# A change to a kernel

A Trainium2 kernel in Tile. Each change is traced through the code before it is run; then its result is given, and at the end why.

## The inputs

From the reference program:

~~~python
D_MODEL = 2048
BATCH = 1
SEQ = 256
DEPTH = 1
ATTN_HEADS = 8
HEAD_DIM = 128
ATTN_WIDTH = ATTN_HEADS * HEAD_DIM
CONV_WIDTH = D_MODEL // 2
CONV_K = 3
MOBA_BLOCK = 256
MOBA_TOP_K = 3
QUERY_CHUNK = 64
D_FF = 4 * D_MODEL
PLE_DIM = 256
RMS_EPS = 1e-6
IN_SIZES = (ATTN_WIDTH, ATTN_WIDTH, ATTN_WIDTH, CONV_WIDTH, CONV_WIDTH, CONV_WIDTH, D_MODEL, D_MODEL)
IN_COLS = sum(IN_SIZES)
kernel_name = 'hybrid_moba_shortconv_block'
_drawn_inputs = setup_inputs
def setup_inputs(seed: int = 0) -> dict:
    key = jax.random.key(seed)
    ks = jax.random.split(key, 16)
    f32 = jnp.float32
    def nrm(k, shape, scale):
        return jax.random.normal(k, shape, f32) * scale
    def gain(k, shape):
        return 1.0 + 0.05 * jax.random.normal(k, shape, f32)
    return {
        'x': nrm(ks[0], (BATCH, SEQ, D_MODEL), 1.0),
        'p': nrm(ks[1], (DEPTH, BATCH, SEQ, PLE_DIM), 1.0),
        'g_mix': gain(ks[2], (DEPTH, D_MODEL)),
        'w_in': nrm(ks[3], (DEPTH, D_MODEL, IN_COLS), D_MODEL ** -0.5),
        'g_q': gain(ks[4], (DEPTH, HEAD_DIM)),
        'g_k': gain(ks[5], (DEPTH, HEAD_DIM)),
        'w_conv': nrm(ks[6], (DEPTH, CONV_K, CONV_WIDTH), CONV_K ** -0.5),
        'w_attn_out': nrm(ks[7], (DEPTH, ATTN_WIDTH, D_MODEL), ATTN_WIDTH ** -0.5),
        'w_conv_out': nrm(ks[8], (DEPTH, CONV_WIDTH, D_MODEL), CONV_WIDTH ** -0.5),
        'w_o': nrm(ks[9], (DEPTH, D_MODEL, D_MODEL), D_MODEL ** -0.5),
        'g_mlp': gain(ks[10], (DEPTH, D_MODEL)),
        'w_up': nrm(ks[11], (DEPTH, D_MODEL, D_FF), D_MODEL ** -0.5),
        'w_down': nrm(ks[12], (DEPTH, D_FF, D_MODEL), D_FF ** -0.5),
        'g_ple': gain(ks[13], (DEPTH, D_MODEL)),
        'w_ple_gate': nrm(ks[14], (DEPTH, D_MODEL, D_MODEL), D_MODEL ** -0.5),
        'w_ple_proj': nrm(ks[15], (DEPTH, PLE_DIM, D_MODEL), PLE_DIM ** -0.5),
    }
def setup_inputs(seed=0):
    import zlib
    import numpy as np
    out = dict(_drawn_inputs(seed))
    spreads = {}
    factors = {'g_q': 8.0, 'g_k': 8.0, 'g_ple': 23.076}
    for name, (base, spread) in spreads.items():
        noise = np.random.default_rng([zlib.crc32(name.encode()), seed]).standard_normal(out[name].shape)
        drawn = base * np.exp(spread * noise) if base else spread * noise
        out[name] = __import__('jax').numpy.asarray(drawn.astype(out[name].dtype))
    for name, factor in factors.items():
        out[name] = (out[name] * factor).astype(out[name].dtype)
    return out
~~~

## The kernel

This version passes the check below. Parts that the changes do not touch are left out, as marked.

~~~python
from contextlib import ExitStack
import concourse.bass as bass
import concourse.tile as tile
from concourse import mybir
from concourse.masks import make_causal_mask, make_identity
from concourse._compat import with_exitstack
F32 = mybir.dt.float32
F32R = mybir.dt.float32r
BF16 = mybir.dt.bfloat16
AF = mybir.ActivationFunctionType
ALU = mybir.AluOpType
AX = mybir.AxisListType
PSUM = bass.MemoryType.PSUM
N_SLOT = 44
N_PART = 17
P = 128
S = 256
D = 2048
NT = S // P
HEADS = 8
HD = 128
CW = 512
KU = 4
UNIT = 2048
HALF = UNIT // 2
EPS = 1e-6
SCALE = HD ** -0.5
MASKED = -3.0e38
G_MIX, G_MLP, G_PLE, G_Q, G_K, W_CONV = 0, 16, 32, 48, 49, 50
N_VEC = W_CONV + 24
@with_exitstack
def hybrid_block_kernel(ctx: ExitStack, tc: tile.TileContext, ins: dict, out: bass.AP):
    nc = tc.nc
    const = ctx.enter_context(tc.tile_pool(name="const", bufs=1))
    wp = ctx.enter_context(tc.tile_pool(name="wp", bufs=N_PART))
    bp = ctx.enter_context(tc.tile_pool(name="bp", bufs=N_SLOT))
    sm = ctx.enter_context(tc.tile_pool(name="sm", bufs=2))
    pp = ctx.enter_context(tc.tile_pool(name="pp", bufs=1, space=PSUM))
    dram = ctx.enter_context(tc.tile_pool(name="dram", bufs=1, space=bass.MemoryType.DRAM))
    def slot(shape, dtype, name):
        return bp.tile(shape, dtype, tag="slot", name=name)
    banks = {"acc": [0, 1, 2, 3, 4, 5], "tr": [6, 7]}
    def psum(kind, shape, name):
        i = banks[kind].pop(0)
        banks[kind].append(i)
        return pp.tile(shape, F32, tag=f"b{i}", name=name)
    def bank(name):
        return psum("acc", [P, CW], name)
    ordered = [False]
    last_split = {}
    def behind(ins):
        prev = last_split[ins.ins.engine]
        order = mybir.DependencyInfo(mybir.DependencyClass.NoSync, mybir.DependencyReason.DATA)
        tc.add_manual_dep(ins.ins, prev, order, reason="behind")
    def inorder(ins):
        return tc.keep_in_program_order(ins) if ordered[0] else ins
    def act(*args, **kw):
        return inorder(nc.scalar.activation(*args, **kw))
    def mm(*args, **kw):
        return inorder(nc.tensor.matmul(*args, **kw))
    ordered_loads = [True]
    def load(*args):
        dma = nc.sync.dma_start(*args)
        return tc.keep_in_program_order(dma) if ordered[0] or ordered_loads[0] else dma
    class vec_ops:
        def __getattr__(self, name):
            return lambda *args, **kw: inorder(getattr(nc.vector, name)(*args, **kw))
    dve = vec_ops()
    vec = const.tile([P, N_VEC], F32, name="vec")
    nc.scalar.dma_start(vec, ins["vec"])
    zero = const.tile([P, CW], BF16, name="zero")
    dve.memset(zero, 0.0)
    idle = psum("tr", [P, CW], "idle")
    for _ in range(9):
        mm(idle, zero[:, :P], zero, start=True, stop=True)
    half = const.tile([P, 8], F32, name="half")
    dve.memset(half, -0.5)
    warm = const.tile([P, 8], F32, name="warm")
    act(warm, half, AF.Copy)
    ident = const.tile([P, P], F32, name="ident")
    make_identity(nc, ident)
    ones = const.tile([P, P], F32, name="ones")
# ... lines 83 to 87 left out
    def col(i):
        return vec[:, i:i + 1]
    def rsqrt_mean(dst, sumsq, n, k):
        dve.tensor_scalar(dst, sumsq, 1.0 / n, EPS, op0=ALU.mult, op1=ALU.add)
        nc.gpsimd.tensor_tensor(dst, dst, half[:, :k], op=ALU.pow)
    def high(hi, src):
        act(hi, src, AF.Copy)
    def low(lo, src, hi):
        dve.tensor_sub(lo, src, hi.bitcast(F32))
    def split(hi, lo, src, gain=None):
        if gain is None:
            pair = act(hi, src, AF.Copy), dve.tensor_sub(lo, src, hi.bitcast(F32))
            last_split.update((i.ins.engine, i.ins.name) for i in pair)
        else:
            act(hi, src, AF.Copy, scale=gain)
            dve.scalar_tensor_tensor(lo, src, gain, hi.bitcast(F32), op0=ALU.mult, op1=ALU.subtract)
    def xsplit(xs, k, src, gain=None, room=None):
        x = slot([P, 2, S], F32R, "x") if room is None else room
        split(x[:, 0, :], x[:, 1, :], src, gain)
        xs[k] = x
    def room(name):
        return wp.tile([P, HALF], F32R, tag="room", name=name)
    pending = []
    def run_pending(n):
        for _ in range(min(n, len(pending))):
            pending.pop(0)()
    def split_half(raw, step=HALF, between=None):
        hi = room("w_hi")
        lo = room("w_lo")
        for i in range(0, HALF, step):
            if between:
                between(i // step)
            split(hi[:, i:i + step], lo[:, i:i + step], raw[:, i:i + step])
        return hi, lo
    def load_unit(w):
        raw = wp.tile([P, UNIT], F32, tag="raw", name="raw", bufs=4)
        load(raw, w)
        return [split_half(raw[:, h * HALF:(h + 1) * HALF]) for h in range(2)]
    def load_half(w):
        raw = wp.tile([P, HALF], F32, tag="raw", name="raw", bufs=4)
        load(raw, w)
        return split_half(raw)
    def load_rows(w):
        raw = wp.tile([P, UNIT], F32, tag="raw", name="raw", bufs=4)
        load(raw.rearrange("p (n f) -> p n f", n=4), w.rearrange("n p f -> p n f"))
        src = raw.rearrange("p (n k m) -> p k n m", n=4, k=KU)
        halves = []
        for h in range(2):
            hi = room("w_hi")
            lo = room("w_lo")
            view = [t.rearrange("p (k n m) -> p k n m", n=4, k=2) for t in (hi, lo)]
            for j in range(2):
                split(view[0][:, j], view[1][:, j], src[:, 2 * h + j])
            halves.append((hi, lo))
        return halves
    def rows(units, xs, name, pops=1):
        nu = len(units)
        ps = [bank(f"ps_{name}_{t}") for t in range(NT)]
        for u, unit in enumerate(units):
            wt = unit()
            for j in range(KU):
                k = KU * u + j
                hi, lo = (p[:, (j % 2) * CW:(j % 2 + 1) * CW] for p in wt[j // 2])
                for t in range(NT):
                    xh, xl = (xs[k][:, i, t * P:(t + 1) * P] for i in range(2))
                    mm(ps[t], xh, hi, start=k == 0, stop=False)
                    mm(ps[t], xh, lo, start=False, stop=False)
                    mm(ps[t], xl, hi, start=False, stop=k == KU * nu - 1)
            run_pending(pops)
        return ps
    def qkv(c, loader=load_unit):
        return [lambda u=u: loader(ins["w_qkv"][c, u]) for u in range(4)]
    def tiles(wname, n, us=range(4)):
        w = ins[wname]
        return [lambda u=u: load_rows(w[n:n + 4, :, u * CW:(u + 1) * CW]) for u in us]
    def tile_of(wt, part, i):
        return wt[i // 8][part][:, (i % 8) * P:(i % 8 + 1) * P]
    def cols(wt, xs, name, at=0, nk=16, flush=None, ps=None):
        ps = bank(f"ps_{name}") if ps is None else ps
        def high(k):
            mm(ps, tile_of(wt, 0, at + k), xs[k].rearrange("p a s -> p (a s)"), start=k == 0, stop=k == nk - 1)
        for k in range(nk - 1):
            if k == flush:
                run_pending(len(pending))
            high(k)
        for k in range(nk):
            mm(ps[:, S:], tile_of(wt, 1, at + k), xs[k][:, 0, :], start=False, stop=False)
        high(nk - 1)
        return ps
    def summed(wt, xs, name, at=0, nk=16):
        ps = bank(f"ps_{name}")
        for k in range(nk):
            for part, i in ((0, 0), (0, 1), (1, 0)):
                mm(ps[:, :S], tile_of(wt, part, at + k), xs[k][:, i, :], start=(k, part, i) == (0, 0, 0), stop=k == nk - 1 and part == 1)
        return ps
    def total(dst, ps):
        act(dst, ps[:, S:], AF.Copy)
        dve.tensor_add(dst, ps[:, :S], dst)
    def temp(name):
        return sm.tile([P, S], F32, tag="temp", name=name, bufs=14)
    def square_sum(ss, i, src):
        if i == 0:
            act(ss, src, AF.Square)
        else:
            sq = slot([P, 2, S], F32, "sq")
            act(sq, src, AF.Square)
            dve.tensor_add(ss, ss, sq)
    def rstd_columns(ss, name, n=2):
        ps = psum("tr", [P, NT], f"ps_ss_{name}")
        for t in range(NT):
            for i in range(n):
                mm(ps[:, t:t + 1], ss[:, i, t * P:(t + 1) * P], ones[:, 0:1], start=i == 0, stop=i == n - 1)
        rstd = const.tile([P, NT], F32, name=f"rstd_{name}")
        rsqrt_mean(rstd, ps, D, NT)
        return rstd
    def one_part(ss):
        dve.tensor_add(ss[:, 0, :], ss[:, 0, :], ss[:, 1, :])
    def rstd_diag(rstd, name):
        diag = slot([P, NT, P], F32, f"diag_{name}")
        for t in range(NT):
            dve.tensor_scalar_mul(diag[:, t, :], ident, rstd[:, t:t + 1])
        return diag
    def rstd_rows(diag, name, tag="rstd_row"):
        ps = psum("tr", [P, S], f"ps_rstd_{name}")
        mm(ps, ones, diag.rearrange("p t s -> p (t s)"), start=True, stop=True)
        row = const.tile([P, S], F32, tag=tag, name=f"rstd_row_{name}")
        act(row, ps, AF.Copy)
        return row
    xT, st0, xraw = {}, {}, {}
    ss0 = slot([P, 2, S], F32, "ss0")
    def load_x(u, k=None):
        if u not in xraw:
            xraw[u] = slot([P, 2, S], F32, f"x_{u}")
        src = ins["xT"][u].rearrange("p (k s) -> p k s", s=S)
        if k is None:
            load(xraw[u], src)
        else:
            load(xraw[u][:, k, :], src[:, k, :])
    def first_chunks(chunks, names):
        ps = [[bank(f"ps_{name}_{t}") for t in range(NT)] for name in names]
        wt, raw = {}, {}
        ordered[0] = True
        def load_w(k, c):
            raw[k, c] = slot([P, CW], F32, "raw_first")
            load(raw[k, c], ins["w_qkv"][chunks[c], k // KU][:, k % KU * CW:(k % KU + 1) * CW])
        def product(c, k):
            hi, lo = (p[:, k % 2 * CW:(k % 2 + 1) * CW] for p in wt[c, k // 2])
            for i, w in ((0, hi), (0, lo), (1, hi)):
                for t in range(NT):
                    mm(ps[c][t], xT[k][:, i, t * P:(t + 1) * P], w, start=k == 0 and (i, w) == (0, hi), stop=k == 15 and i == 1)
        def parts(c, k):
            if k % 2 == 0:
                wt[c, k // 2] = room("w_hi"), room("w_lo")
            return [p[:, k % 2 * CW:(k % 2 + 1) * CW] for p in wt[c, k // 2]]
        def load_k(k):
            if k == 0:
                load_w(0, 0)
                load_x(0, 0)
                load_w(0, 1)
                load_w(0, 2)
                load_x(0, 1)
            elif k < 16:
                for c in range(3):
                    load_w(k, c)
                if k % 2 == 1 and k < 15:
                    load_x(k // 2 + 1)
# ... lines 254 to 286 left out
    def tokens(ps, name):
        parts = []
        for t in range(NT):
            raw = slot([P, CW], F32, f"{name}_{t}")
            act(raw, ps[t], AF.Copy, scale=st0["col"][:, t:t + 1])
            parts.append(raw)
        return parts
    def qk_evac(ps, name):
        parts = tokens(ps, name)
        ssq = sm.tile([P, NT, 4], F32, tag="ssqh", name=f"ssq_{name}")
        for t in range(NT):
            junk = sm.tile([P, HD], F32, tag="junk", name="junk", bufs=1)
            for h in range(4):
                act(junk, parts[t][:, h * HD:(h + 1) * HD], AF.Square, accum_out=ssq[:, t, h:h + 1])
        rinv = sm.tile([P, NT, 4, 1], F32, tag="rinvh", name=f"rinv_{name}")
# ... lines 302 to 309 left out
        return rows_out
    def turn_out(dst, src, room=None):
        blocks = slot(src.shape, F32, "blocks") if room is None else room
        dve.transpose(blocks, src)
        nc.gpsimd.dma_start(dst, blocks if len(dst.shape) == 2 else blocks.rearrange("t (h c) -> t h c", c=S))
    def turn_in(dst, src):
        blocks = src.rearrange("(a i) (n b j) -> b i n a j", i=32, b=4, j=32)
        for b in range(4):
            nc.gpsimd.dma_start(dst[b * 32:(b + 1) * 32].rearrange("i n (a j) -> i n a j", j=32), blocks[b])
    def turned_room(name, tokens=S, columns=CW):
        return dram.tile([tokens, columns], F32, name=name)
    attnT, heads = {}, {}
    def head(h):
        c = h // 4
        o = (h % 4) * HD
        st = {}
        def fetch():
            st["qk"] = slot([P, 2, S], F32, f"qkT_{h}")
            for i, src in enumerate((qs[c], ks[c])):
                turn_in(st["qk"][:, i:i + 1, :], src[:, o:o + HD])
        def scores():
# ... lines 331 to 338 left out
            nmax = sm.tile([P, NT], F32, tag="nmax", name=f"nmax_{h}")
            den = sm.tile([P, NT], F32, tag="den", name=f"den_{h}")
# ... lines 341 to 350 left out
        def values():
            pT = st["pT"]
            ps = psum("tr", [P, S], f"ps_o_{h}")
            mm(ps, vs[c][0][:, o:o + HD], pT[:, 0:2, :], start=True, stop=False)
            mm(ps[:, P:], vs[c][1][:, o:o + HD], pT[:, 2, :], start=False, stop=True)
            xsplit(attnT, h, ps)
# ... lines 357 to 380 left out
    def conv(j):
        u, cb = (t[:, j % 2, :] for t in turned_c[j // 2])
        y = temp("y")
        behind(act(y, u, AF.Copy, scale=col(W_CONV + 16 + j)))
        for d, w in ((1, 8), (2, 0)):
            behind(dve.scalar_tensor_tensor(y[:, d:], u[:, :S - d], col(W_CONV + w + j), y[:, d:], op0=ALU.mult, op1=ALU.add))
        behind(dve.tensor_mul(y, y, cb))
        xsplit(convT, j, y)
    def turned_tiles(parts, name, room=None):
        out = dram.tile([2, S, S], F32, name=f"turned_{name}")
        for t in range(NT):
            turn_out(out[:, t * P:(t + 1) * P, :].rearrange("h t c -> t h c"), parts[t])
        halves = []
        for i in range(2):
            halves.append(slot([P, 2, S], F32, f"{name}_{i}") if room is None else room[:, 2 * i:2 * i + 2, :])
            turn_in(halves[i], out[i])
        return halves
    for q in range(2):
        u = tokens(rows(tiles("w_in", 8 + 4 * q), xT, f"cc_{q}"), f"u_{q}")
        ps = rows(tiles("w_in", 16 + 4 * q), xT, f"cx_{q}")
        for t in range(NT):
            dve.scalar_tensor_tensor(u[t], ps[t], st0["col"][:, t:t + 1], u[t], op0=ALU.mult, op1=ALU.mult)
        u = turned_tiles(u, f"uT_{q}", wp.tile([P, 4, S], F32, tag="room", name="uT"))
        cb = tokens(rows(tiles("w_in", 4 * q), xT, f"cb_{q}"), f"cb_{q}")
        for i, pair in enumerate(zip(u, turned_tiles(cb, f"cbT_{q}"))):
            turned_c[2 * q + i] = pair
    pending.extend([none] * 10)
    for j in range(4, 8):
        pending.extend((lambda j=j: conv(j), none))
    def transposed(n, src, done):
        ps = psum("tr", [P, 2, S], f"tr_{n}")
        for i in range(2):
            o = (n + i) % 4 * P
            for t in range(NT):
                nc.tensor.transpose(ps[:, i, t * P:(t + 1) * P], src[t][:, o:o + P], ident)
        done(n, ps)
    mT, m_raw = {}, {}
    def split_m(n, src):
        room = wp.tile([P, 2, 2, S], F32R, tag="room", name="x_m") if n < 4 else None
        for i in range(2):
            xsplit(mT, n + i, src[i], room=None if room is None else room[:, i])
    def fetch_m(n, src):
        m_raw[n] = [temp(f"m_{n + i}") for i in range(2)]
        for i in range(2):
            o = (n + i) % 4 * P
            turn_in(m_raw[n][i].unsqueeze(1), src[:, o:o + P])
    for c in range(4):
        gates = []
# ... lines 429 to 435 left out
        for i, xs in enumerate((attnT, convT)):
# ... lines 437 to 452 left out
    def add_to_r(n, src):
        dst = r[n // 2][:, n % 2, :]
        for i in range(2):
            dve.tensor_add(dst, src[:, i * S:(i + 1) * S], dst)
# ... lines 457 to 461 left out
    r_kept = [dram.tile([P, 2, S], F32, tag=f"r{u}", name=f"r_kept_{u}") for u in range(8)]
    for n in range(16):
        add_to_r(n, cols(load_unit(ins["w_o"][n]), mT, f"o_{n}", flush=12))
        xsplit(hT, n, r[n // 2][:, n % 2, :], col(G_MLP + n))
        if n % 2 == 1:
            square_sum(ss1, n // 2, r[n // 2])
            if n == 15:
                one_part(ss1)
            nc.gpsimd.dma_start(r_kept[n // 2], r[n // 2])
    LEAD = 6
    N_GROUP, GROUP = 8, 3
    N_BOTH = N_GROUP * GROUP
    hP = {}
    uT, u_raw, wS, sums, wU, evac = {}, {}, {}, {}, {}, {}
    banks["acc"], banks["tr"] = [4, 5, 6], [2, 3]
    prod = {}
    units = [("up", i) for i in range(64)] + [("dn", (3, n)) for n in range(8, 16)]
    NU = len(units)
    units += [("pg", (n, n + 1, h)) for h in (1, 0) for n in range(0, LEAD, 2)]
    gates = {}
    items = []
    for i in range(N_GROUP):
        for side in ((0, 1), (1, 0))[i % 2]:
            items += [(side, j) for j in range(GROUP * i, GROUP * (i + 1))]
    items += [(0, j) for j in range(N_BOTH, 32)]
    first_of, last_of, seen, run = set(), set(), set(), []
    for a, b in zip([None] + items, items):
        if a is None or a[0] != b[0]:
            first_of.add(b)
            if a:
                last_of.add(a)
    FIRST = 5
    PAUSES = 4
    staged = {g: [] for g in range(-2, NU + 4)}
    g, pauses = FIRST - 1, 0
    for a in items[:-1]:
        g = max(g + 1, 2 * a[1] + 3)
        if a in first_of and pauses < PAUSES and items.index(a) > 2 * GROUP:
            pauses += 1
            g += 1
        if a[1] >= N_BOTH:
            left = len(items) - 1 - items.index(a)
            g = max(g, NU - 4 - 2 * left)
        staged[g] = [(a, x) for x in range(4)]
    assert g < NU - 3
    staged[NU - 3], staged[NU - 2] = [[(items[-1], x) for x in xs] for xs in ((0, 1), (2, 3))]
    def gate_part(n, wt, ks, first):
        ps = gates[n]
        def high_part(k):
            mm(ps, wt[0][:, k % 8 * P:(k % 8 + 1) * P], hP[k].rearrange("p a s -> p (a s)"), start=first and k == ks[0], stop=not first and k == ks[-1])
        last = 2 if first else 1
        for k in ks[:-last]:
            high_part(k)
        for k in ks:
            mm(ps[:, S:], wt[1][:, k % 8 * P:(k % 8 + 1) * P], hP[k][:, 0, :], start=False, stop=False)
        for k in ks[-last:]:
            high_part(k)
    def load_raw(g):
        if g < len(units) and g not in wU:
            kind, i = units[g]
            wU[g] = [wp.tile([P, UNIT], F32, tag="raw", name="raw", bufs=4)]
            if kind == "pg":
                for k, n in enumerate(i[:2]):
                    load(wU[g][0][:, k * HALF:(k + 1) * HALF], ins["w_ple_gate"][n][:, i[2] * HALF:(i[2] + 1) * HALF])
            else:
                load(wU[g][0], ins["w_up"][i] if kind == "up" else ins["w_down"][16 * i[0] + i[1]])
    def half_tiles(name):
        return tuple(room(f"{name}_{t}") for t in ("hi", "lo"))
    def unit_half(g, h):
        if g >= len(units):
            return (lambda: None,) * 2
        raw = wU[g][0][:, h * HALF:(h + 1) * HALF]
        hi, lo = half_tiles("w")
        wU[g].append((hi, lo))
        return lambda: high(hi, raw), lambda: low(lo, raw, hi)
    def load_pair(a):
        side, j = a
        q, k, n0 = j // 8, 2 * (j % 8), 8 * side
        raw = wp.tile([P, 4, CW], F32, tag="raw", name="raw_s", bufs=4)
        for i, (n, d) in enumerate(((0, 0), (4, 1), (4, 0), (0, 1))):
            n += 16 * q + n0
            src = ins["w_down"][n:n + 4, :, (k + d) * P:(k + d + 1) * P]
            load(raw[:, i, :].rearrange("p (n m) -> p n m", n=4), src.rearrange("n p m -> p n m"))
        wS[a] = {"raw": raw}
    def sum_u(j):
        a11, a12, a21, a22 = (u_raw[2 * j + k][:, t * P:(t + 1) * P] for t in range(2) for k in range(2))
        s = slot([P, 4, P], F32, "s_raw")
        dve.tensor_add(s[:, 0, :], a21, a22)
        dve.tensor_sub(s[:, 1, :], s[:, 0, :], a11)
        dve.tensor_sub(s[:, 2, :], a11, a21)
        dve.tensor_sub(s[:, 3, :], a12, s[:, 1, :])
        return s
    def evacuated(ps, name, scale=None):
        st = slot([P, CW], F32, name)
        if scale is None:
            act(st, ps, AF.Copy)
        else:
            act(st, ps, AF.Copy, scale=scale)
        return st
    def keep(w, names, hi, lo):
        for i, name in enumerate(names):
            w[name] = hi[:, i * CW:(i + 1) * CW], lo[:, i * CW:(i + 1) * CW]
    def make(a, xs, between):
        w, j = wS[a], a[1]
        raw = w["raw"]
        flat = "p a f -> p (a f)"
        if 0 in xs:
            new = j not in sums
            if new:
                s = sum_u(j)
                sums[j] = tuple(slot([P, 4, P], F32R, f"s_{i}") for i in range(2))
            sh, sl = sums[j]
            for i in range(4):
                w[f"S{i + 1}"] = sh[:, i, :], sl[:, i, :]
            hi, lo = half_tiles("b")
            keep(w, ("B11", "B22"), hi, lo)
            src = raw[:, 0:2, :].rearrange(flat)
            high(hi, src)
            if new:
                high(sh, s)
            low(lo, src, hi)
            b21 = w["B21"] = tuple(slot([P, CW], F32R, f"b21_{n}") for n in range(2))
            between()
            high(b21[0], raw[:, 3, :])
            dve.tensor_sub(raw[:, 0:3:2, :], raw[:, 0:2, :], raw[:, 2:3, :].to_broadcast([P, 2, CW]))
            dve.tensor_add(raw[:, 1, :], raw[:, 1, :], raw[:, 0, :])
            low(b21[1], raw[:, 3, :], b21[0])
            if new:
                low(sl, s, sh)
            hi, lo = half_tiles("t13")
            keep(w, ("T1", "T3"), hi, lo)
            src = raw[:, 0:3:2, :]
            view = [t.rearrange("p (a f) -> p a f", a=2) for t in (hi, lo)]
            high(view[0], src)
            w["t24"] = lambda: dve.tensor_sub(raw[:, 3, :], raw[:, 1, :], raw[:, 3, :])
            if 3 in xs:
                w.pop("t24")()
            low(view[1], src, view[0])
        else:
            between()
        if 3 in xs:
            if "t24" in w:
                w.pop("t24")()
            hi, lo = half_tiles("t24")
            keep(w, ("T2", "T4"), hi, lo)
            src = raw[:, 1:4:2, :]
            view = [t.rearrange("p (a f) -> p a f", a=2) for t in (hi, lo)]
            high(view[0], src)
            low(view[1], src, view[0])
    PRODUCTS = ((("P1", "A11", "B11", 0, 3), ("P3", "S4", "B22", 0, 3)),
                (("P5", "S1", "T1", 0, 3), ("P7", "S3", "T3", 0, 2)),
                (("P7", "S3", "T3", 2, 3), ("P2", "A12", "B21", 0, 3)),
                (("P6", "S2", "T2", 0, 3), ("P4", "A22", "T4", 0, 3)))
    NAMES = ("P1", "P5", "P3", "P7", "P2", "P6", "P4")
    def products(a, x):
        j = a[1]
        for name, left, b, n0, n1 in PRODUCTS[x]:
            if a in first_of and n0 == 0:
                prod[name] = pp.tile([P, CW], F32, tag=f"b{int(name[1]) - 1}", name=name)
            if left[0] == "A":
                at = slice((int(left[1]) - 1) * P, int(left[1]) * P)
                xs = [uT[2 * j + int(left[2]) - 1][:, h, at] for h in range(2)]
            else:
                xs = wS[a][left]
            for n in range(n0, n1):
                mm(prod[name], xs[n == 2], wS[a][b][n == 1], start=a in first_of and n == 0, stop=(a in last_of or a == items[-1]) and n == 2)
    parts = {(side, name): dram.tile([P, CW], F32, tag=f"part_{side}_{name}", name=f"part_{side}_{name}") for side in range(2) for name in NAMES}
    stored = set()
    def store(side, name):
        st = evacuated(prod[name], "part")
        how = {"accum_op": ALU.add} if (side, name) in stored else {}
        stored.add((side, name))
        nc.gpsimd.dma_start(parts[side, name], st, **how)
    def scaled(dst, src, by, plus):
        dve.scalar_tensor_tensor(dst, src, by, plus, op0=ALU.mult, op1=ALU.add)
    summed_parts, turned_parts = {}, {}
    def fetch_parts(side):
        a, b = summed_parts[side] = [wp.tile([P, 4, CW], F32, tag="raw", name="raw_p", bufs=4) for _ in range(2)]
        for t, names in ((a, NAMES[:4]), (b, NAMES[4:])):
            for i, name in enumerate(names):
                load(t[:, i, :], parts[side, name])
    def sum_parts(side):
        a, b = summed_parts[side]
        (p1, p5, p3, p7), (p2, p6, p4, z) = ([t[:, i, :] for i in range(4)] for t in (a, b))
        act(z, p1, AF.Copy, scale=up0)
        act(p1, p1, AF.Copy, scale=up1)
        scaled(p2, p2, up0, z)
        scaled(z, p5, down0, z)
        scaled(p3, p3, up0, z)
        scaled(p7, p7, up1, p1)
        scaled(p7, p6, up1, p7)
        scaled(p3, p6, up0, p3)
        scaled(p4, p4, down1, p7)
        scaled(p5, p5, down1, p7)
        summed_parts[side] = ((p2, p3), (p4, p5))
    def turn_parts(side):
        for h in range(2):
            room = turned_parts[side, h] = dram.tile([2, S, S], F32, name=f"turned_s_{side}_{h}")
            for t in range(NT):
                turn_out(room[:, t * P:(t + 1) * P, :].rearrange("h t c -> t h c"), summed_parts[side][t][h])
    def add_parts(side):
        for u in range(4 * side, 4 * side + 4):
            st = slot([P, 2, S], F32, "part_in")
            turn_in(st, turned_parts[side, u % 4 // 2][u % 2])
            nc.gpsimd.dma_start(r_kept[u], st, accum_op=ALU.add)
    def up_sum(k, st):
        a = u_raw[k] = temp("a")
        dve.tensor_add(a, st[:, :S], st[:, S:])
    def up_high(k):
        act(u_raw[k], u_raw[k], AF.Relu)
        act(u_raw[k], u_raw[k], AF.Square)
        if k % 2 == 0 and k < 2 * N_BOTH:
            uT[k] = sm.tile([P, 2, P], F32R, tag="temp", name="x_first", bufs=14)
        else:
            uT[k] = slot([P, 2, S], F32R, "x")
        high(uT[k][:, 0, :], u_raw[k][:, :uT[k].shape[2]])
    def up_low(k):
        low(uT[k][:, 1, :], u_raw[k][:, :uT[k].shape[2]], uT[k][:, 0, :])
    def enter_high(n):
        hP[n] = slot([P, 2, S], F32R, "x")
        act(hP[n][:, 0, :], r[n // 2][:, n % 2, :], AF.Copy, scale=col(G_PLE + n))
    def enter_low(n):
        x = hP[n]
        dve.scalar_tensor_tensor(x[:, 1, :], r[n // 2][:, n % 2, :], col(G_PLE + n), x[:, 0, :].bitcast(F32), op0=ALU.mult, op1=ALU.subtract)
    squares = {}
    def square(u):
        squares[u] = slot([P, 2, S], F32, "sq") if squares else ss2
        act(squares[u], r[u], AF.Square)
    def add_square(u):
        if squares[u] is not ss2:
            dve.tensor_add(ss2, ss2, squares[u])
    def dn_done(q, n, st):
        y = temp("y_dn")
        dve.tensor_add(y, st[:, :S], st[:, S:])
        dve.tensor_mul(y, y, row1)
        to = r[n // 2][:, n % 2, :]
        if n < 12:
            nc.gpsimd.dma_start(to, y, accum_op=ALU.add)
        else:
            dve.tensor_add(to, to, y)
    def load_r(u):
        r[u] = slot([P, 2, S], F32, f"r_{u}")
        nc.gpsimd.dma_start(r[u], r_kept[u])
    fetching = {NU - 12: 0, NU - 10: 1}
    summing = {NU - 11: 0, NU - 9: 1}
    for g in range(2):
        load_raw(g)
        for h in range(2):
            for work in unit_half(g, h):
                work()
    load_raw(2)
    made = 1
    ended = None
    for g in range(NU):
        kind, i = units[g]
        ordered[0] = g > 1
        if g in (5, 7):
            banks["acc"] = [7, 5] if g == 5 else [7]
        reach = 1 if FIRST <= g < NU - 7 else 2
        load_raw(g + reach + 1)
        for a, x in staged[g + 1 if g >= 1 else g]:
            if x == 0:
                load_pair(a)
        if g in fetching:
            fetch_parts(fetching[g])
        for u in {NU - 7: (4, 5, 6, 7), NU - 5: (0, 1), NU - 4: (2, 3)}.get(g, ()):
            load_r(u)
        if g == NU - 3:
            ss2 = slot([P, 2, S], F32, "ss2")
        if g == NU - 2:
            praw = slot([P, 2, S], F32, "p")
            load(praw, ins["pT"].rearrange("p (k s) -> p k s", s=S))
        xs = hT if kind == "up" else {k: uT[16 * i[0] + k] for k in range(16)}
        ps = cols(wU[g][1:], xs, f"{kind}_{g}")
        if g == 0:
            rstd1 = rstd_columns(ss1, "mlp", 1)
            scales = const.tile([P, 2 * NT], F32, name="scales")
            dve.tensor_mul(scales[:, :NT], rstd1, rstd1)
            dve.tensor_scalar_mul(scales[:, NT:], scales[:, :NT], -1.0)
            up0, up1, down0, down1 = (scales[:, t:t + 1] for t in range(2 * NT))
        if g == 1:
            row1 = rstd_rows(rstd_diag(scales, "mlp"), "mlp")
        done = [n for n in range(g) if n in evac] if g > 1 else []
        ups = [units[n][1] for n in done if units[n][0] == "up"]
        for n in done:
            if units[n][0] == "up":
                up_sum(units[n][1], evac.pop(n))
        halves = []
        while made < g + reach:
            made += 1
            load_raw(made)
            halves += [(made, 0), (made, 1)]
        early = halves if staged[g] else halves[:1]
        for h in early:
            on_act, on_dve = unit_half(*h)
            on_act()
            on_dve()
        for k in ups:
            up_high(k)
        for k in ups:
            up_low(k)
        for n in done:
            if units[n][0] == "dn":
                dn_done(*units[n][1], evac.pop(n))
        if ended is not None:
            for name in NAMES:
                store(ended[0], name)
            ended = None
        taken = []
        def take():
            if not taken:
                taken.append(evacuated(ps, kind))
        late = kind == "up" and i == 63
        if staged[g]:
            a = staged[g][0][0]
            make(a, [x for _, x in staged[g]], (lambda: None) if g == NU - 1 else take)
        for h in halves[len(early):]:
            for work in unit_half(*h):
                work()
        if g in summing:
            sum_parts(summing[g])
            turn_parts(summing[g])
            add_parts(summing[g])
        entering = {NU - 2: (8, 9), NU - 1: (10, 11, 12, 13, 14)}.get(g, ())
        for n in entering:
            enter_high(n)
            if n % 2 == 1:
                square(n // 2)
        if g == NU - 1:
            p1 = [evacuated(prod["P1"], "p1", by) for by in (up0, up1)]
        for n in entering:
            enter_low(n)
        if g == NU - 1:
            d, e = (slot([P, CW], F32, n) for n in "de")
            scaled(d, prod["P5"], down0, p1[0])
            scaled(e, prod["P3"], up0, d)
        take()
        evac[g] = taken[0]
        if late:
            up_sum(i, evac.pop(g))
            up_high(i)
            up_low(i)
        for a, x in staged[g - 1]:
            products(a, x)
            if a in last_of and x == 3:
                ended = a
    half_of = {(n, h): (NU + n // 2 + (1 - h) * LEAD // 2, n % 2) for n in range(LEAD) for h in range(2)}
    def half_gate(n, h):
        g, i = half_of[n, h]
        if h == 1:
            gates[n] = bank(f"ps_pg_{n}")
        gate_part(n, wU[g][1 + i], range(8 * h, 8 * h + 8), h == 1)
    def prepare(n, h):
        g, i = half_of[n, h]
        if i == 0 and g not in wU:
            load_raw(g)
        return unit_half(g, i)
    def split_gate(n, h):
        for work in prepare(n, h):
            work()
    turned = {}
    def turn(n, m):
        transposed(n, m, lambda n, ps: turned.update({n // 2: ps}))
    def end_r(u):
        dve.tensor_add(r[u], turned[u], r[u])
        for n in (2 * u, 2 * u + 1):
            enter_high(n)
        square(u)
    def enter(u):
        for n in (2 * u, 2 * u + 1):
            enter_low(n)
# ... lines 833 to 847 left out
    def gate_high(n, h):
        do, low_part[n, h] = prepare(n, h)
        do()
# ... lines 851 to 922 left out
def _chunks(w):
    import numpy as _np
    k, n = w.shape
    w = w.reshape(k // (KU * P), KU, P, n // CW, CW).transpose(3, 0, 2, 1, 4)
    return _np.ascontiguousarray(w).reshape(n // CW, k // (KU * P), P, UNIT)
def _tiles(w):
    import numpy as _np
    k, n = w.shape
    w = w.reshape(k // D, 16, P, n // P, P).transpose(0, 3, 2, 1, 4)
    return _np.ascontiguousarray(w).reshape(-1, P, UNIT)
def kernel(**inputs):
# ... lines 934 to 937 left out
    def pairs(v):
        t = v.T.reshape(-1, 2, P, S).transpose(0, 2, 1, 3)
        return _np.ascontiguousarray(t).reshape(-1, P, 2 * S)
# ... lines 941 to 952 left out
    ins = {
        k: nc.dram_tensor(f"in_{k}_dram", v.shape, mybir.dt.from_np(v.dtype), kind="ExternalInput").ap()
        for k, v in lay.items()
    }
    out = nc.dram_tensor("out_dram", (D, S), F32, kind="ExternalOutput").ap()
# ... lines 958 to 962 left out
~~~

## The check

Each version is built for the chip and then run in the instruction-level simulator with its race detector on. The run must end, and the outputs must be finite and agree with the reference within bounds. A version can fail by a data race, a semaphore race, a deadlock, NaN or inf, wrong values, a read of memory that it has not written, or a refusal by the build. The simulator fills memory that was never written with NaN and refuses most reads of bytes that still belong to an earlier tile. Tile gives a tile its slot at its first write; tiles of one tag take their slots in the order in which the code first writes them, while other ready work may be reordered; a deadlock over slots is found when the kernel is built.

## Change 1, to the kernel above

~~~diff
--- before.py
+++ after.py
@@ -12,7 +12,7 @@
 AX = mybir.AxisListType
 PSUM = bass.MemoryType.PSUM
 N_SLOT = 44
-N_PART = 17
+N_PART = 8
 P = 128
 S = 256
 D = 2048
@@ -105,15 +105,13 @@
         x = slot([P, 2, S], F32R, "x") if room is None else room
         split(x[:, 0, :], x[:, 1, :], src, gain)
         xs[k] = x
-    def room(name):
-        return wp.tile([P, HALF], F32R, tag="room", name=name)
     pending = []
     def run_pending(n):
         for _ in range(min(n, len(pending))):
             pending.pop(0)()
     def split_half(raw, step=HALF, between=None):
-        hi = room("w_hi")
-        lo = room("w_lo")
+        hi = wp.tile([P, HALF], F32R, tag="hi", name="w_hi")
+        lo = wp.tile([P, HALF], F32R, tag="lo", name="w_lo")
         for i in range(0, HALF, step):
             if between:
                 between(i // step)
@@ -133,8 +131,8 @@
         src = raw.rearrange("p (n k m) -> p k n m", n=4, k=KU)
         halves = []
         for h in range(2):
-            hi = room("w_hi")
-            lo = room("w_lo")
+            hi = wp.tile([P, HALF], F32R, tag="hi", name="w_hi")
+            lo = wp.tile([P, HALF], F32R, tag="lo", name="w_lo")
             view = [t.rearrange("p (k n m) -> p k n m", n=4, k=2) for t in (hi, lo)]
             for j in range(2):
                 split(view[0][:, j], view[1][:, j], src[:, 2 * h + j])
@@ -184,7 +182,7 @@
         act(dst, ps[:, S:], AF.Copy)
         dve.tensor_add(dst, ps[:, :S], dst)
     def temp(name):
-        return sm.tile([P, S], F32, tag="temp", name=name, bufs=14)
+        return sm.tile([P, S], F32, tag="temp", name=name, bufs=10)
     def square_sum(ss, i, src):
         if i == 0:
             act(ss, src, AF.Square)
@@ -237,7 +235,7 @@
                     mm(ps[c][t], xT[k][:, i, t * P:(t + 1) * P], w, start=k == 0 and (i, w) == (0, hi), stop=k == 15 and i == 1)
         def parts(c, k):
             if k % 2 == 0:
-                wt[c, k // 2] = room("w_hi"), room("w_lo")
+                wt[c, k // 2] = tuple(wp.tile([P, HALF], F32R, tag=n, name=f"w_{n}") for n in ("hi", "lo"))
             return [p[:, k % 2 * CW:(k % 2 + 1) * CW] for p in wt[c, k // 2]]
         def load_k(k):
             if k == 0:
@@ -400,7 +398,7 @@
         ps = rows(tiles("w_in", 16 + 4 * q), xT, f"cx_{q}")
         for t in range(NT):
             dve.scalar_tensor_tensor(u[t], ps[t], st0["col"][:, t:t + 1], u[t], op0=ALU.mult, op1=ALU.mult)
-        u = turned_tiles(u, f"uT_{q}", wp.tile([P, 4, S], F32, tag="room", name="uT"))
+        u = turned_tiles(u, f"uT_{q}", wp.tile([P, 4, S], F32, tag="t", name="uT", bufs=2))
         cb = tokens(rows(tiles("w_in", 4 * q), xT, f"cb_{q}"), f"cb_{q}")
         for i, pair in enumerate(zip(u, turned_tiles(cb, f"cbT_{q}"))):
             turned_c[2 * q + i] = pair
@@ -416,7 +414,7 @@
         done(n, ps)
     mT, m_raw = {}, {}
     def split_m(n, src):
-        room = wp.tile([P, 2, 2, S], F32R, tag="room", name="x_m") if n < 4 else None
+        room = wp.tile([P, 2, 2, S], F32R, tag="t", name="x_m", bufs=2) if n < 4 else None
         for i in range(2):
             xsplit(mT, n + i, src[i], room=None if room is None else room[:, i])
     def fetch_m(n, src):
@@ -469,7 +467,7 @@
                 one_part(ss1)
             nc.gpsimd.dma_start(r_kept[n // 2], r[n // 2])
     LEAD = 6
-    N_GROUP, GROUP = 8, 3
+    N_GROUP, GROUP = 6, 4
     N_BOTH = N_GROUP * GROUP
     hP = {}
     uT, u_raw, wS, sums, wU, evac = {}, {}, {}, {}, {}, {}
@@ -491,20 +489,15 @@
             if a:
                 last_of.add(a)
     FIRST = 5
-    PAUSES = 4
+    HALVED = {(0, 0), (0, 9)}
     staged = {g: [] for g in range(-2, NU + 4)}
-    g, pauses = FIRST - 1, 0
-    for a in items[:-1]:
-        g = max(g + 1, 2 * a[1] + 3)
-        if a in first_of and pauses < PAUSES and items.index(a) > 2 * GROUP:
-            pauses += 1
+    g = FIRST
+    for a in items:
+        assert g >= 2 * a[1] + 3
+        for xs in ((0, 1), (2, 3)) if a in HALVED or a[1] >= N_BOTH else ((0, 1, 2, 3),):
+            staged[g] = [(a, x) for x in xs]
             g += 1
-        if a[1] >= N_BOTH:
-            left = len(items) - 1 - items.index(a)
-            g = max(g, NU - 4 - 2 * left)
-        staged[g] = [(a, x) for x in range(4)]
-    assert g < NU - 3
-    staged[NU - 3], staged[NU - 2] = [[(items[-1], x) for x in xs] for xs in ((0, 1), (2, 3))]
+    assert g == NU - 1
     def gate_part(n, wt, ks, first):
         ps = gates[n]
         def high_part(k):
@@ -525,8 +518,8 @@
                     load(wU[g][0][:, k * HALF:(k + 1) * HALF], ins["w_ple_gate"][n][:, i[2] * HALF:(i[2] + 1) * HALF])
             else:
                 load(wU[g][0], ins["w_up"][i] if kind == "up" else ins["w_down"][16 * i[0] + i[1]])
-    def half_tiles(name):
-        return tuple(room(f"{name}_{t}") for t in ("hi", "lo"))
+    def half_tiles(name, spare=False):
+        return tuple(wp.tile([P, HALF], F32R, tag="t" if spare else t, name=f"{name}_{t}", bufs=2 if spare else None) for t in ("hi", "lo"))
     def unit_half(g, h):
         if g >= len(units):
             return (lambda: None,) * 2
@@ -561,14 +554,14 @@
     def keep(w, names, hi, lo):
         for i, name in enumerate(names):
             w[name] = hi[:, i * CW:(i + 1) * CW], lo[:, i * CW:(i + 1) * CW]
-    def make(a, xs, between):
+    def make(a, xs, evacuate):
         w, j = wS[a], a[1]
         raw = w["raw"]
         flat = "p a f -> p (a f)"
+        fresh = None
         if 0 in xs:
-            new = j not in sums
-            if new:
-                s = sum_u(j)
+            if j not in sums:
+                fresh = sum_u(j)
                 sums[j] = tuple(slot([P, 4, P], F32R, f"s_{i}") for i in range(2))
             sh, sl = sums[j]
             for i in range(4):
@@ -577,42 +570,44 @@
             keep(w, ("B11", "B22"), hi, lo)
             src = raw[:, 0:2, :].rearrange(flat)
             high(hi, src)
-            if new:
-                high(sh, s)
+            fill()
+            if fresh is not None:
+                high(sh, fresh)
+            fill()
             low(lo, src, hi)
+            fill(len(filling))
+            evacuate()
+        if 2 in xs:
             b21 = w["B21"] = tuple(slot([P, CW], F32R, f"b21_{n}") for n in range(2))
-            between()
             high(b21[0], raw[:, 3, :])
+        if 0 in xs:
             dve.tensor_sub(raw[:, 0:3:2, :], raw[:, 0:2, :], raw[:, 2:3, :].to_broadcast([P, 2, CW]))
+        if 2 in xs:
             dve.tensor_add(raw[:, 1, :], raw[:, 1, :], raw[:, 0, :])
             low(b21[1], raw[:, 3, :], b21[0])
-            if new:
-                low(sl, s, sh)
-            hi, lo = half_tiles("t13")
-            keep(w, ("T1", "T3"), hi, lo)
-            src = raw[:, 0:3:2, :]
-            view = [t.rearrange("p (a f) -> p a f", a=2) for t in (hi, lo)]
-            high(view[0], src)
-            w["t24"] = lambda: dve.tensor_sub(raw[:, 3, :], raw[:, 1, :], raw[:, 3, :])
-            if 3 in xs:
-                w.pop("t24")()
-            low(view[1], src, view[0])
-        else:
-            between()
-        if 3 in xs:
-            if "t24" in w:
-                w.pop("t24")()
-            hi, lo = half_tiles("t24")
-            keep(w, ("T2", "T4"), hi, lo)
-            src = raw[:, 1:4:2, :]
-            view = [t.rearrange("p (a f) -> p a f", a=2) for t in (hi, lo)]
-            high(view[0], src)
-            low(view[1], src, view[0])
+            dve.tensor_sub(raw[:, 3, :], raw[:, 1, :], raw[:, 3, :])
+        if fresh is not None:
+            low(sl, fresh, sh)
+        halves = "p (a f) -> p a f"
+        if 0 in xs:
+            t13 = w["t13"] = half_tiles("t13")
+            keep(w, ("T1", "T3"), *t13)
+            view = [t.rearrange(halves, a=2) for t in t13]
+            high(view[0], raw[:, 0:3:2, :])
+            low(view[1], raw[:, 0:3:2, :], view[0])
+        if 2 in xs:
+            t24 = half_tiles("t24", items.index(a) % 2 == 0)
+            keep(w, ("T2", "T4"), *t24)
+            view = [t.rearrange(halves, a=2) for t in t24]
+            high(view[0], raw[:, 1:4:2, :])
+            if 0 not in xs:
+                evacuate()
+            low(view[1], raw[:, 1:4:2, :], view[0])
     PRODUCTS = ((("P1", "A11", "B11", 0, 3), ("P3", "S4", "B22", 0, 3)),
                 (("P5", "S1", "T1", 0, 3), ("P7", "S3", "T3", 0, 2)),
                 (("P7", "S3", "T3", 2, 3), ("P2", "A12", "B21", 0, 3)),
                 (("P6", "S2", "T2", 0, 3), ("P4", "A22", "T4", 0, 3)))
-    NAMES = ("P1", "P5", "P3", "P7", "P2", "P6", "P4")
+    NAMES = ("P1", "P3", "P5", "P7", "P2", "P6", "P4")
     def products(a, x):
         j = a[1]
         for name, left, b, n0, n1 in PRODUCTS[x]:
@@ -620,7 +615,8 @@
                 prod[name] = pp.tile([P, CW], F32, tag=f"b{int(name[1]) - 1}", name=name)
             if left[0] == "A":
                 at = slice((int(left[1]) - 1) * P, int(left[1]) * P)
-                xs = [uT[2 * j + int(left[2]) - 1][:, h, at] for h in range(2)]
+                k = 2 * j + int(left[2]) - 1
+                xs = [uT[k][:, h, at] if k in uT else first_half(k)[:, h, :] for h in range(2)]
             else:
                 xs = wS[a][left]
             for n in range(n0, n1):
@@ -634,49 +630,63 @@
         nc.gpsimd.dma_start(parts[side, name], st, **how)
     def scaled(dst, src, by, plus):
         dve.scalar_tensor_tensor(dst, src, by, plus, op0=ALU.mult, op1=ALU.add)
-    summed_parts, turned_parts = {}, {}
-    def fetch_parts(side):
-        a, b = summed_parts[side] = [wp.tile([P, 4, CW], F32, tag="raw", name="raw_p", bufs=4) for _ in range(2)]
-        for t, names in ((a, NAMES[:4]), (b, NAMES[4:])):
-            for i, name in enumerate(names):
-                load(t[:, i, :], parts[side, name])
-    def sum_parts(side):
-        a, b = summed_parts[side]
-        (p1, p5, p3, p7), (p2, p6, p4, z) = ([t[:, i, :] for i in range(4)] for t in (a, b))
-        act(z, p1, AF.Copy, scale=up0)
-        act(p1, p1, AF.Copy, scale=up1)
-        scaled(p2, p2, up0, z)
-        scaled(z, p5, down0, z)
-        scaled(p3, p3, up0, z)
-        scaled(p7, p7, up1, p1)
-        scaled(p7, p6, up1, p7)
-        scaled(p3, p6, up0, p3)
-        scaled(p4, p4, down1, p7)
-        scaled(p5, p5, down1, p7)
-        summed_parts[side] = ((p2, p3), (p4, p5))
-    def turn_parts(side):
-        for h in range(2):
-            room = turned_parts[side, h] = dram.tile([2, S, S], F32, name=f"turned_s_{side}_{h}")
-            for t in range(NT):
-                turn_out(room[:, t * P:(t + 1) * P, :].rearrange("h t c -> t h c"), summed_parts[side][t][h])
-    def add_parts(side):
-        for u in range(4 * side, 4 * side + 4):
-            st = slot([P, 2, S], F32, "part_in")
-            turn_in(st, turned_parts[side, u % 4 // 2][u % 2])
-            nc.gpsimd.dma_start(r_kept[u], st, accum_op=ALU.add)
+    ORDER = ("P5", "P4", "P2", "P3", "P1", "P7", "P6")
+    jobs = []
+    def fetch_part(side, h):
+        t = wp.tile([P, 8, S], F32, tag="raw", name="raw_p", bufs=4)
+        for i, name in enumerate(ORDER):
+            load(t[:, i, :], parts[side, name][:, h * S:(h + 1) * S])
+        p5, p4, p2, p3, p1, p7, p6, z = (t[:, i, :] for i in range(8))
+        out = [turned_room(f"turned_s_{side}_{h}_{i}", columns=S) for i in range(2)]
+        def first():
+            act(z, p1, AF.Copy, scale=up0)
+            act(p1, p1, AF.Copy, scale=up1)
+        def turn():
+            blocks = wp.tile([P, 4, S], F32, tag="t", name="blocks", bufs=2)
+            dve.transpose(blocks.rearrange("p a s -> p (a s)"), t[:, 0:4, :].rearrange("p a s -> p (a s)"))
+            for i, half in ((2, 0), (3, 0), (1, 1), (0, 1)):
+                nc.gpsimd.dma_start(out[i in (0, 3)][half * P:(half + 1) * P, :], blocks[:, i, :])
+            for i in range(2):
+                u = 4 * side + 2 * i + h
+                st = slot([P, 2, S], F32, "part_in")
+                turn_in(st, out[i])
+                nc.gpsimd.dma_start(r_kept[u], st, accum_op=ALU.add)
+        jobs.extend((
+            first,
+            lambda: (scaled(p2, p2, up0, z), scaled(z, p5, down0, z)),
+            lambda: (scaled(p3, p3, up0, z), scaled(p7, p7, up1, p1)),
+            lambda: (scaled(p7, p6, up1, p7), scaled(p3, p6, up0, p3)),
+            lambda: (scaled(p4, p4, down1, p7), scaled(p5, p5, down1, p7)),
+            turn,
+        ))
+    filling = []
+    def fill(n=1):
+        for _ in range(min(n, len(filling))):
+            store(*filling.pop(0))
+    firsts = {}
+    def first_half(k):
+        return firsts[k // 4][:, k % 4 // 2]
     def up_sum(k, st):
         a = u_raw[k] = temp("a")
         dve.tensor_add(a, st[:, :S], st[:, S:])
+    def up_parts(k):
+        if k in uT:
+            return uT[k], u_raw[k]
+        return first_half(k), u_raw[k][:, :P]
     def up_high(k):
         act(u_raw[k], u_raw[k], AF.Relu)
+        fill()
         act(u_raw[k], u_raw[k], AF.Square)
-        if k % 2 == 0 and k < 2 * N_BOTH:
-            uT[k] = sm.tile([P, 2, P], F32R, tag="temp", name="x_first", bufs=14)
-        else:
+        fill()
+        if k % 2 or k >= 2 * N_BOTH:
             uT[k] = slot([P, 2, S], F32R, "x")
-        high(uT[k][:, 0, :], u_raw[k][:, :uT[k].shape[2]])
+        elif k % 4 == 0:
+            firsts[k // 4] = slot([P, 2, 2, P], F32R, "x_first")
+        x, src = up_parts(k)
+        high(x[:, 0, :], src)
     def up_low(k):
-        low(uT[k][:, 1, :], u_raw[k][:, :uT[k].shape[2]], uT[k][:, 0, :])
+        x, src = up_parts(k)
+        low(x[:, 1, :], src, x[:, 0, :])
     def enter_high(n):
         hP[n] = slot([P, 2, S], F32R, "x")
         act(hP[n][:, 0, :], r[n // 2][:, n % 2, :], AF.Copy, scale=col(G_PLE + n))
@@ -702,8 +712,7 @@
     def load_r(u):
         r[u] = slot([P, 2, S], F32, f"r_{u}")
         nc.gpsimd.dma_start(r[u], r_kept[u])
-    fetching = {NU - 12: 0, NU - 10: 1}
-    summing = {NU - 11: 0, NU - 9: 1}
+    fetching = {NU - 18: (1, 0), NU - 16: (1, 1), NU - 13: (0, 0), NU - 11: (0, 1)}
     for g in range(2):
         load_raw(g)
         for h in range(2):
@@ -717,14 +726,15 @@
         ordered[0] = g > 1
         if g in (5, 7):
             banks["acc"] = [7, 5] if g == 5 else [7]
-        reach = 1 if FIRST <= g < NU - 7 else 2
-        load_raw(g + reach + 1)
-        for a, x in staged[g + 1 if g >= 1 else g]:
+        reach = 1 if FIRST <= g < NU - 8 else 2
+        for n in range(g + 2, g + reach + 2):
+            load_raw(n)
+        for a, x in staged[g + 1]:
             if x == 0:
                 load_pair(a)
         if g in fetching:
-            fetch_parts(fetching[g])
-        for u in {NU - 7: (4, 5, 6, 7), NU - 5: (0, 1), NU - 4: (2, 3)}.get(g, ()):
+            fetch_part(*fetching[g])
+        for u in {NU - 8: (4, 5, 6, 7), NU - 5: (0, 1), NU - 4: (2, 3)}.get(g, ()):
             load_r(u)
         if g == NU - 3:
             ss2 = slot([P, 2, S], F32, "ss2")
@@ -743,45 +753,34 @@
             row1 = rstd_rows(rstd_diag(scales, "mlp"), "mlp")
         done = [n for n in range(g) if n in evac] if g > 1 else []
         ups = [units[n][1] for n in done if units[n][0] == "up"]
-        for n in done:
-            if units[n][0] == "up":
-                up_sum(units[n][1], evac.pop(n))
+        for k in ups:
+            up_sum(k, evac.pop(done.pop(0)))
         halves = []
         while made < g + reach:
             made += 1
             load_raw(made)
             halves += [(made, 0), (made, 1)]
-        early = halves if staged[g] else halves[:1]
-        for h in early:
+        for h in halves:
             on_act, on_dve = unit_half(*h)
             on_act()
+            fill()
             on_dve()
         for k in ups:
             up_high(k)
         for k in ups:
             up_low(k)
         for n in done:
-            if units[n][0] == "dn":
-                dn_done(*units[n][1], evac.pop(n))
-        if ended is not None:
-            for name in NAMES:
-                store(ended[0], name)
-            ended = None
+            dn_done(*units[n][1], evac.pop(n))
         taken = []
         def take():
             if not taken:
                 taken.append(evacuated(ps, kind))
-        late = kind == "up" and i == 63
         if staged[g]:
-            a = staged[g][0][0]
-            make(a, [x for _, x in staged[g]], (lambda: None) if g == NU - 1 else take)
-        for h in halves[len(early):]:
-            for work in unit_half(*h):
-                work()
-        if g in summing:
-            sum_parts(summing[g])
-            turn_parts(summing[g])
-            add_parts(summing[g])
+            make(staged[g][0][0], [x for _, x in staged[g]], take)
+        fill(len(filling))
+        take()
+        for _ in range(min(2, len(jobs))):
+            jobs.pop(0)()
         entering = {NU - 2: (8, 9), NU - 1: (10, 11, 12, 13, 14)}.get(g, ())
         for n in entering:
             enter_high(n)
@@ -795,16 +794,16 @@
             d, e = (slot([P, CW], F32, n) for n in "de")
             scaled(d, prod["P5"], down0, p1[0])
             scaled(e, prod["P3"], up0, d)
-        take()
         evac[g] = taken[0]
-        if late:
+        if kind == "up" and i == 63:
             up_sum(i, evac.pop(g))
             up_high(i)
             up_low(i)
         for a, x in staged[g - 1]:
             products(a, x)
             if a in last_of and x == 3:
-                ended = a
+                filling.extend((a[0], name) for name in NAMES)
+    assert not jobs
     half_of = {(n, h): (NU + n // 2 + (1 - h) * LEAD // 2, n % 2) for n in range(LEAD) for h in range(2)}
     def half_gate(n, h):
         g, i = half_of[n, h]
~~~

### Trace

1. Hunks in order.
- `N_PART` 17 to 8. Tag `room` splits into `hi`, `lo` (8 each) and `t` (`bufs=2`).
- `split_half`, `load_rows` and `parts` take `hi`/`lo`. `uT` and `x_m` take `t`.
- `temp` goes from 14 to 10 buffers.
- `N_GROUP, GROUP = 6, 4`, with a new `staged` loop and `HALVED`.
- `half_tiles` gains `spare`, and `make` is reordered.
- `NAMES` is reordered. `products` reads `first_half`.
- `fetch_part`, `jobs`, `fill` and `filling` are new. `up_high`/`up_low` use `firsts`.
- `fetching`, `reach`, the `load_r` times and the main loop change. The uses of `ended` go.

2. Space, in bytes per partition. Before: `room` 17×4096 = 69632, `temp` 14×1024 = 14336, sum 83968. After: `hi` 32768, `lo` 32768, `t` 8192, `temp` 10240, sum 83968. Tag `raw` (4×8192) and tag `slot` (44×2048) stay. The total is unchanged.

3. Does the schedule satisfy `assert g >= 2 * a[1] + 3` and `assert g == NU - 1`? NU = 72. (0,0) takes 5 and 6, (0,1) 7, (0,2) 8, (0,3) 9 (needs 9). (1,0..3) take 10–13, (1,4..7) 14–17 (the last needs 17), (0,4..7) 18–21. (0,8) is 22, (0,9) 23–24, (0,10) 25, (0,11) 26 (needs 25), (1,8..11) 27–30. (1,12..15) take 31–34 (needs 33), (0,12..15) 35–38, (0,16..19) 39–42 (needs 41), (1,16..19) 43–46, (1,20..23) 47–50 (needs 49), (0,20..23) 51–54. (0,24..31) take two each, 55–70. g ends at 71, so both asserts hold.

4. PSUM. `banks["acc"]` is [7, 5] from g=5 and [7] from g=7. Products at g=6 are x=0,1 of (0,0), opening banks 0, 2, 4, 6. Bank 5 holds g=6's `ps`, evacuated in g=6; P6 opens it at g=7. Later every `take()` precedes the next `cols`. P7's third product has n0=2, so it opens no tile, and `start` needs n==0.

5. Can a new run overwrite unsaved sums? `filling.extend(...)` comes at the end of a unit, and `fill(len(filling))` runs in the next unit before `products`. `prod[name]` is therefore read before it is rebound. After (0,11): products at 27, stores in 28, and (1,8) reopens the banks at the end of 28. Each store is an ACT copy into a slot, then a DMA, plain the first time and accumulating later, since `stored` persists.

6. `make` on a split item. x=0,1 changes only raw planes 0 and 2; planes 1 and 3 survive to the next unit, where `high(b21[0], raw[:, 3, :])`, the add into plane 1 and the subtraction into plane 3 follow. Within x=2, `low(b21[1], raw[:, 3, :], b21[0])` precedes the subtraction. P5 and the first part of P7 need only T1/T3 and S1/S3, all made at x=0. `low(sl, fresh, sh)` runs in the same call. The values match the old formulas.

7. `first_half`: k=0 and k=2 fill `firsts[0][:, 0]` and `[:, 1]`; k=46 fills `firsts[11][:, 1]`. A11 alone reads an even k, with tokens 0–127. A12 and A22 read odd k in `uT`. From k=48 all are full. Every write comes at g=k+1, before the item at 2j+3.

8. `temp` with 10 buffers. `u_raw[k]` opens at g=k+1 and dies at the first `make` of its j. The open count at g is g−2j, with j the oldest unused: 5 at g=5, 6 at 14, 7 at 31, 39, 47 and 55, and 7 at 57, 59, 61 and 63. At 65 six remain beside `y_dn`. It never reaches 10. The earlier use by `fetch_m` and `conv` depends partly on left-out lines.

9. `hi`/`lo` with 8. In unit g, `cols(g)` can finish first, freeing its pairs. Still held: unit g+1 (2), item g−1 (2 or 3), item g (2 or 3). The choice `items.index(a) % 2 == 0` alternates, so the steady sum is 7. With reach 2 near the end: four unit pairs, T13 and T24 of the old item, B and T13 of the new, at most 8. On a run change the fills finish before T13 is requested, so the products that free tiles are not held behind it.

10. `t` with 2. `uT` of q=0,1 is released by all `conv`; mixing needs `convT` as an operand, so `x_m` can follow. Does `blocks` lock? Its turns are at 56, 59, 62 and 65. At 56 the spare t24 of (0,24) holds both slots until products in unit 57. The DVE transpose waits, but `cols(57)` needs tiles split in 56 and bank 7 evacuated by `take()`, both ahead of the transpose, and the products of x=2,3 need nothing after it. The same reasoning holds at 65 for (0,28). It stalls without forming a cycle, provided the order kept is per engine, as the existing look-ahead loads suggest.

11. `raw` with 4. At 54: raw 55, raw 56, pair (0,23), pair (0,24), then the first part, which waits for raw 55, read in 54's halves before the job. At 61: part (0,0), pair 27, raw 62, raw 63, then part (0,1) after raw 62. At 64: part, pair 28, raw 65, raw 66; raw 67 waits for raw 65, split first. At 65 four are held. Each wait is met by earlier readers.

12. Slots, 44. At g=28: hT 16, odd `uT` 6, `firsts` 3, sums 8, b21 4, evacuations 2, so 39 before the part copies, which only await DMAs. At 52: 16+8+2+8+4+2 = 40. At 63 about 40. At 71 `take()` now precedes the entering tiles, so most `uT` is free. No cycle appears.

13. Parts. Two jobs per unit: parts finish at 56, 59, 62, 65, so `assert not jobs` holds. Side 1's last store is in unit 52, before its fetch at 54. Side 0's saved runs end in 44; the last run stays in PSUM. Mapping: p2 to `out[0]` rows 0–127, p3 to `out[1]` rows 0–127, p4 and p5 to rows 128–255 of `out[0]` and `out[1]`. u = 4·side+2i+h agrees with the old u%4//2 and u%2. `z` is written by `first` before any read. Turns for u=4..7 end at 59, loaded at 64; for u=0..3 at 65, loaded at 67 and 68.

14. `up_sum(k, evac.pop(done.pop(0)))` pairs properly since up units sort first; at g=2 it pops units 0 and 1. At g=5 `made` is already 6, and at g=64 the range loads 66 and 67. Left-out lines in `finish`, `first_chunks` and `head` cannot be checked for the removed `room` helper or temp use.

15. No fault was found. The riskiest new access is `blocks` in the two-deep tag `t` at unit 56. It is closed by `take()` standing before `jobs.pop(0)()`, which lets PE reach the freeing products. The ten-deep `temp` in unseen lines is the remaining doubt. The forecast is a pass.

Verdict before the run: it passes the check (chance of passing: 79 in 100).

### Result

The version passed the check. It also gave the right result on a Trainium2 chip.

## Why change 1 passed

A near version deadlocked:

~~~text
DeadlockException: Deadlock detected!
Tile ps_dn_65_11914 (needed by I-11915, InstMatmult from kernel.py::60) is waiting for a slot of tag 'b7' of pool 'pp' (bufs=1); all of that tag's slots are held by ps_dn_64_11834.
Tile raw_11867 (needed by I-11868, InstDMACopy from kernel.py::63) is waiting for a slot of tag 'raw' (without tag= or offset=, a tile's tag is its name) of pool 'wp' (bufs=4); all of that tag's slots are held by raw_11819, raw_p_11538, raw_s_11632, raw_s_11821.
If the tiles on a line above must be live at the same time, raise bufs= for their tag or give some of them another tag.
  line 956, in kernel: with tile.TileContext(nc) as tc:
~~~

From that version to this one:

~~~diff
--- before.py
+++ after.py
@@ -728,5 +728,6 @@
             banks["acc"] = [7, 5] if g == 5 else [7]
         reach = 1 if FIRST <= g < NU - 8 else 2
-        load_raw(g + reach + 1)
+        for n in range(g + 2, g + reach + 2):
+            load_raw(n)
         for a, x in staged[g + 1]:
             if x == 0:
~~~

The tightest place is the switch of `reach` from 1 to 2 at g = NU - 8 = 64. `for n in range(g + 2, g + reach + 2)` loads raw 66 and then raw 67, ahead of `load_pair` for (0,29).

The near version's `load_raw(g + reach + 1)` issued raw 67 and skipped 66. Raw 66 was requested only by `load_raw(made)`. Its message fits: `raw_11867` is likely raw 66, and the holders are likely raw 67 (`raw_11819`), the part fetched at 61 (`raw_p_11538`), pair 28 (`raw_s_11632`) and pair 29 (`raw_s_11821`). The work that frees each holder comes later on the ordered engines: pair 28 in `make`, the part in `jobs`, raw 67 in unit 65, and pair 29 in unit 66, where the second half of its split item is made. ACT and DVE wait at the split of 66, so `take()` never evacuates `ps_dn_64`, and `ps_dn_65` waits for b7.

Here raw 67 can wait for raw 65, and pair 29 for raw 66 or 67 or pair 28, without blocking an earlier split. The rule comes from the code's ordering and the slot rule of the check: in a full tag, a tile must not be requested behind holders whose last readers all come after its own reader on the ordered engines.

The first kernel had the same single call. Its switch came at g = 65, with both parts already summed (61 and 63) and pair 29 consumed in 64, so raw 67 found a slot.

The trace in hindsight. Steps 11 and 14 decided it: at 64 the range loads 66 and 67, and raw 67 waits for raw 65, which is split first. Step 11 leaves out pair 29, also requested in 64, and the last step ranks `blocks` in tag `t` as riskiest, while the near run broke in `raw`.

Step 7 is false at its ends: "Every write comes at g=k+1". k=0 is written at g=2 and k=63 at g=63. Step 8's "`u_raw[k]` opens at g=k+1" has the same two exceptions; its peak of 7 stands.

The pass settles the build doubts: the waits on `blocks`, eight `hi`/`lo`, 44 slots, and ten `temp` in the unseen users. Step 10 leaned on a guess about per-engine order, and step 12's "about 40" is an estimate.

To carry over. When a look-ahead distance grows in mid-loop, list which indices each load call requests at the switch, and check that none is skipped and then requested behind later tiles of the same full tag whose readers come later on ordered engines.
